# A change to a kernel

A Trainium2 kernel in Tile. Each change is traced through the code before it is run; then its result is given, and at the end why.

## The inputs

From the reference program:

~~~python
D_MODEL = 1024
BATCH = 1
SEQ = 2048
DEPTH = 2
CHUNK = 64
QBLK = 128
HEAD_DIM = 64
NORM_EPS = 1e-6
A_HEADS = 4
A_QK_WIDTH = A_HEADS * 2 * HEAD_DIM
A_VDIM = 2 * HEAD_DIM
A_WIDTH = A_HEADS * A_VDIM
B_HEADS = 8
B_WIDTH = B_HEADS * HEAD_DIM
C_HEADS = 8
C_KV_HEADS = 2
C_GROUP = C_HEADS // C_KV_HEADS
C_WIDTH = C_HEADS * HEAD_DIM
C_KV_WIDTH = C_KV_HEADS * HEAD_DIM
WINDOW = 128
WIN_CHUNKS = WINDOW // CHUNK
D_HEADS = 8
D_WIDTH = D_HEADS * HEAD_DIM
D_LEFT_CHUNKS = 8
D_BAND = (D_LEFT_CHUNKS + 1) * CHUNK
REL_MAX = 256
REL_SIZE = REL_MAX + CHUNK
EVEN_SPLITS = (A_QK_WIDTH, A_QK_WIDTH, A_WIDTH, A_WIDTH, B_WIDTH, B_WIDTH, B_WIDTH, B_WIDTH, B_HEADS)
ODD_SPLITS = (C_WIDTH, C_KV_WIDTH, C_KV_WIDTH, C_WIDTH, D_WIDTH, D_WIDTH, D_WIDTH, D_WIDTH)
P_EVEN = sum(EVEN_SPLITS)
P_ODD = sum(ODD_SPLITS)
MIX_EVEN = A_WIDTH + B_WIDTH
MIX_ODD = C_WIDTH + D_WIDTH
kernel_name = "hybrid_chunk_causal_attn_trunk"
_drawn_inputs = setup_inputs
def setup_inputs(seed: int = 0) -> dict:
    key = jax.random.key(seed)
    ne = (DEPTH + 1) // 2
    no = DEPTH // 2
    ks = jax.random.split(key, 23)
    def nrm(k, shape, s):
        return s * jax.random.normal(k, shape, jnp.float32)
    def gain(k, shape):
        return 1.0 + 0.1 * jax.random.normal(k, shape, jnp.float32)
    return {
        "x": jax.random.normal(ks[0], (BATCH, SEQ, D_MODEL), jnp.float32),
        "even_ln_g": gain(ks[1], (ne, D_MODEL)),
        "even_w_in": nrm(ks[2], (ne, D_MODEL, P_EVEN), D_MODEL ** -0.5),
        "even_w_out": nrm(ks[3], (ne, MIX_EVEN, D_MODEL), MIX_EVEN ** -0.5),
        "a_q_norm_g": gain(ks[4], (ne, HEAD_DIM)),
        "a_k_norm_g": gain(ks[5], (ne, HEAD_DIM)),
        "a_lambda_q1": nrm(ks[6], (ne, HEAD_DIM), 0.1),
        "a_lambda_k1": nrm(ks[7], (ne, HEAD_DIM), 0.1),
        "a_lambda_q2": nrm(ks[8], (ne, HEAD_DIM), 0.1),
        "a_lambda_k2": nrm(ks[9], (ne, HEAD_DIM), 0.1),
        "a_subln_g": gain(ks[10], (ne, A_VDIM)),
        "b_q_norm_g": gain(ks[11], (ne, HEAD_DIM)),
        "b_k_norm_g": gain(ks[12], (ne, HEAD_DIM)),
        "b_forget_bias": 3.0 + nrm(ks[13], (ne, B_HEADS), 0.5),
        "odd_ln_g": gain(ks[14], (no, D_MODEL)),
        "odd_w_in": nrm(ks[15], (no, D_MODEL, P_ODD), D_MODEL ** -0.5),
        "odd_w_out": nrm(ks[16], (no, MIX_ODD, D_MODEL), MIX_ODD ** -0.5),
        "c_q_norm_g": gain(ks[17], (no, HEAD_DIM)),
        "c_k_norm_g": gain(ks[18], (no, HEAD_DIM)),
        "c_sinks": nrm(ks[19], (no, C_HEADS), 0.5),
        "d_q_norm_g": gain(ks[20], (no, HEAD_DIM)),
        "d_k_norm_g": gain(ks[21], (no, HEAD_DIM)),
        "d_rel_bias": nrm(ks[22], (no, D_HEADS, REL_SIZE), 0.5),
    }
def setup_inputs(seed=0):
    import zlib
    import numpy as np
    out = dict(_drawn_inputs(seed))
    spreads = {}
    factors = {'a_lambda_q1': 6.566,
     'a_lambda_k2': 8.0,
     'b_q_norm_g': 5.909,
     'b_k_norm_g': 6.595,
     'odd_ln_g': 2.875,
     'c_q_norm_g': 6.991,
     'c_k_norm_g': 6.98,
     'c_sinks': 8.0,
     'd_q_norm_g': 8.0,
     'd_k_norm_g': 8.0,
     'd_rel_bias': 3.949}
    for name, (base, spread) in spreads.items():
        noise = np.random.default_rng([zlib.crc32(name.encode()), seed]).standard_normal(out[name].shape)
        drawn = base * np.exp(spread * noise) if base else spread * noise
        out[name] = jnp.asarray(drawn.astype(out[name].dtype))
    for name, factor in factors.items():
        out[name] = (out[name] * factor).astype(out[name].dtype)
    return out
~~~

## The kernel

This version passes the check below. Parts that the changes do not touch are left out, as marked.

~~~python
import math
from contextlib import ExitStack
import concourse.bass as bass
import concourse.tile as tile
from concourse import mybir
from concourse._compat import with_exitstack
from concourse.masks import make_identity
F32 = mybir.dt.float32
F32R = mybir.dt.float32r
F16 = mybir.dt.float16
BF16 = mybir.dt.bfloat16
I32 = mybir.dt.int32
# ... lines 13 to 15 left out
P = 128
# ... lines 17 to 19 left out
KB = DM // P
EPS = 1e-6
NEG = -1e30
PSCALE = float(2 ** 14)
class Step:
    def __init__(self, st, x, p, q=None, v=None):
        self.st, self.x, self.p, self.q, self.v = st, x, p, q, v
    def t(self):
        def run():
            for g in [self.st[k] for k in ("fink", "fin") if k in self.st]:
                for _ in g:
                    pass
        return [(0.4, run)]
def merge(streams):
    order = []
    for si, (lo, hi, pieces) in enumerate(streams):
        total = sum(c for c, _ in pieces) or 1.0
        at = 0.0
        for pi, (c, f) in enumerate(pieces):
            order.append((lo + (hi - lo) * (at + 0.5 * c) / total, si, pi, f))
            at += c
    for _, _, _, f in sorted(order, key=lambda o: o[:3]):
        f()
class Trunk:
    def __init__(self, ctx, tc, t):
        self.ctx, self.tc, self.nc, self.t = ctx, tc, tc.nc, t
# ... lines 46 to 52 stand in the diff
        self.sm = pool("sm", 6)
        self.dram = pool("dram", 1, space=bass.MemoryType.DRAM)
        self.pz = pool("pz", 2, space=bass.MemoryType.PSUM)
        self.pS = pool("pS", 2, space=bass.MemoryType.PSUM)
        self.pT = pool("pT", 2, space=bass.MemoryType.PSUM)
        self.pO = pool("pO", 2, space=bass.MemoryType.PSUM)
        self.idf = self.const.tile([P, P], F32, name="idf")
        make_identity(nc, self.idf[:])
        self.idr = self.const.tile([P, P], F32R, name="idr")
        nc.vector.tensor_copy(self.idr[:], self.idf[:])
        self.mhalf = self.const.tile([P, 8], F32, name="mhalf")
        nc.vector.memset(self.mhalf[:], -0.5)
        def dt_(n, s):
            return [self.dram.tile(s, F32, name=f"{n}{b}") for b in range(NT)]
        self.xT = [dt_("xTa", [P, KB * P]), dt_("xTb", [P, KB * P])]
        self.mix = [dt_("mixa", [P, DM]), dt_("mixb", [P, DM])]
        self.x1 = dt_("x1_", [P, DM])
        self.cumd = [self.dram.tile([8, 512], F32, name=f"cumd{i}") for i in range(4)]
    def split(self, hi, lo, src, hi_eng, lo_eng):
        nc = self.nc
        if hi_eng is nc.scalar:
            nc.scalar.activation(hi, src, AF.Copy)
        else:
            hi_eng.tensor_copy(hi, src)
        h = hi.bitcast(F32) if hi.dtype == F32R else hi
        lo_eng.tensor_tensor(out=lo, in0=src, in1=h, op=ALU.subtract)
    def rstd(self, ssq, n, count, tag):
        nc = self.nc
        v = self.sm.tile([P, n], F32, tag=f"v{tag}", name="v")
        nc.vector.tensor_scalar(out=v[:], in0=ssq, scalar1=1.0 / count, scalar2=EPS, op0=ALU.mult, op1=ALU.add)
        y = self.sm.tile([P, n], F32, tag=f"y{tag}", name="y")
        nc.gpsimd.tensor_tensor(out=y[:], in0=v[:], in1=self.mhalf[:, :n], op=ALU.pow)
        q = self.sm.tile([P, n], F32, tag=f"q{tag}", name="q")
        nc.vector.tensor_tensor(out=q[:], in0=y[:], in1=y[:], op=ALU.mult)
        nc.vector.scalar_tensor_tensor(out=q[:], in0=q[:], scalar=-0.5, in1=v[:], op0=ALU.mult, op1=ALU.mult)
        nc.vector.scalar_tensor_tensor(out=y[:], in0=q[:], scalar=1.5, in1=y[:], op0=ALU.add, op1=ALU.mult)
        return y
    def bcast_vec(self, pool, src, n, name, **k):
        v = pool.tile([P, n], F32, name=name, **k)
        self.nc.sync.dma_start(v[:], src.broadcast_to([P, n]))
        return v
    def qk_gain(self, gq, gk, name, scale=0.125):
        nc = self.nc
        a = self.bcast_vec(self.const, gq, 64, name + "q")
        b = self.bcast_vec(self.ap, gk, 64, name + "k", tag="kn", bufs=1)
        nc.vector.scalar_tensor_tensor(out=a[:], in0=a[:], scalar=scale, in1=b[:], op0=ALU.mult, op1=ALU.mult)
        return a
    def load_w(self, src, n=512, ktag=False):
        nc = self.nc
        if ktag:
            w = self.kvp.tile([P, 2, 512], F32R, tag="K", name="wk", bufs=5)
            hi, lo = w[:, 0, :n], w[:, 1, :n]
        elif n == 256:
            w = self.wp.tile([P, 2, 256], F32R, tag="w", name="wkv")
            hi, lo = w[:, 0], w[:, 1]
        else:
            hi = self.wp.tile([P, 512], F32R, tag="w", name="wh")[:, :n]
            lo = self.wp.tile([P, 512], F32R, tag="w", name="wl")[:, :n]
        raw = self.wp.tile([P, 512], F32, tag="wraw", name="wraw", bufs=2)[:, :n]
        nc.sync.dma_start(raw, src)
        self.split(hi, lo, raw, nc.scalar, nc.gpsimd)
        return hi, lo
    def norm_T(self, x, dst):
        nc = self.nc
        ssq = self.sm.tile([P, 1], F32, tag="xss", name="xss")
        xt = self.ap.tile([P, KB, P], F32, tag="pt", name="xnT", bufs=3)
        xf = xt[:].rearrange("p k t -> p (k t)")
        xn = x
        nc.scalar.activation(xf, x[:], AF.Square, accum_out=ssq[:])
        r = self.rstd(ssq[:], 1, DM, "x")
        nc.vector.scalar_tensor_tensor(out=xn[:], in0=x[:], scalar=r[:, 0:1], in1=self.lng[:], op0=ALU.mult, op1=ALU.mult)
        for half in range(2):
            ps = self.pT.tile([P, 512], F32, tag="t", name="psx")
            for i in range(4):
                kb = 4 * half + i
                nc.tensor.transpose(ps[:, P * i:P * i + P], xn[:, P * kb:P * kb + P], self.idf[:])
            o = xf[:, 512 * half:512 * half + 512]
            if half == 0:
                nc.scalar.activation(o, ps[:], AF.Copy)
            else:
                nc.vector.tensor_copy(o, ps[:])
# ... lines 134 to 136 left out
        h = self.xp.tile([P, KB, P], F32R, tag="xh", name="xh")
        l = self.xp.tile([P, KB, P], F32R, tag="xl", name="xl")
        return h, l
    def load_x(self, st, src):
        nc = self.nc
        h, l = st["x"] = self.x_tiles()
        hf, lf = (a[:].rearrange("p k t -> p (k t)") for a in (h, l))
        for i in range(2):
            s = slice(512 * i, 512 * i + 512)
            raw = self.wp.tile([P, 512], F32, tag="xraw", name="xraw", bufs=2)
            nc.sync.dma_start(raw[:], src[:, s])
            self.split(hf[:, s], lf[:, s], raw[:], nc.scalar, nc.gpsimd)
    def proj(self, st, ps, w, n):
        nc = self.nc
        def piece(kb):
            xh, xl = st["x"]
            wh, wl = w[kb]
            nc.tensor.matmul(ps(), xh[:, kb, :], wh, start=(kb == 0), stop=False)
# ... lines 155 to 160 stand in the diff
        sq = ap.tile([P, n, 64], F32, tag="sq", name="sq", bufs=1)
        nc.scalar.activation(sq[:].rearrange("p h d -> p (h d)"), z[:, :n * 64], AF.Square)
        ssq = self.sm.tile([P, n], F32, tag="ssq", name="ssq")
        nc.vector.tensor_reduce(out=ssq[:], in_=sq[:], axis=AX.X, op=ALU.add)
# ... lines 165 to 174 stand in the diff
            khl = ap.tile([P, nk, 2, 64], F32R, tag="khl", name="khl", bufs=1)
            self.split(khl[:, :, 0], khl[:, :, 1], kn[:], nc.vector, nc.gpsimd)
        qhls = []
        for s0 in range(0, nq, 2):
            qhl = ap.tile([P, 2, 2, 2, 64], F32R, tag="qhl", name="qhl", bufs=2)
            src = zn[:, s0:s0 + 2, :].unsqueeze(2).broadcast_to([P, 2, 2, 64])
            nc.scalar.activation(qhl[:, :, 0], src, AF.Copy)
            nc.gpsimd.tensor_tensor(out=qhl[:, :, 1], in0=src, in1=qhl[:, :, 0].bitcast(F32), op=ALU.subtract)
            qhls.append(qhl)
        yield
        if nk:
# ... lines 186 to 192 stand in the diff
            pt = self.pT.tile([P, 2, 2, P], F32R, tag="t", name="ptq")
            for s in range(2):
                for h in range(2):
                    nc.tensor.transpose(pt[:, s, h, :], qhl[:, s, h].rearrange("p a d -> p (a d)"), self.idr[:])
            nc.scalar.activation(qT[:], pt[:].bitcast(F32), AF.Copy)
            qs += [qT[:, 0], qT[:, 1]]
        if nq:
            st["q"] = qs
    def v_triple(self, ps, out, n):
        nc = self.nc
# ... lines 203 to 221 stand in the diff
        cuts = []
        b = kb0
        while b < kb0 + m:
            e = min((b // 4 + 1) * 4, kb0 + m)
            cuts.append((b, e - b))
            b = e
        state = dict(prev=float(3e38), ci=0)
        def piece(i, b, n):
            if i == 0:
                state["mx"] = self.sm.tile([P, 8], F32, tag="mx", name="mx")
            if (b - kb0) // 8 >= len(row_st["rows"]):
                row_st["rows"].append((self.ap.tile([P, 1024], F32, tag="row", name="row", bufs=6), min(8, kb0 + m - b)))
            row = row_st["rows"][-1][0]
            c0 = (b - kb0) % 8 * P if kb0 == 0 else (b - kb0) * P
            ps = self.pS.tile([P, 512], F32, tag="s", name="pss")
            w = n * P
            k = ks[b // 4]
            for j in range(2):
                nc.tensor.matmul(ps[:, :w], q()[:, j, :], k[:, slot, (b % 4) * P:(b % 4) * P + w], start=(j == 0), stop=(j == 1))
            for off, nn, bt in bias(b, n):
                c = state["ci"]
                nc.vector.tensor_tensor_reduce(
                    out=row[:, c0 + off:c0 + off + nn], in0=ps[:, off:off + nn], in1=bt, op0=ALU.add, op1=ALU.min,
                    scale=-scale, scalar=state["prev"], accum_out=state["mx"][:, c:c + 1])
# ... lines 246 to 256 stand in the diff
        for i, (row, hm) in enumerate(rows):
            nc.scalar.activation(row[:, :hm * P], row[:, :hm * P], AF.Exp, scale=-1.0, bias=nmax, accum_out=s[:, i:i + 1])
# ... lines 259 to 264 stand in the diff
        hls = {}
        def tr(gi):
            g = groups[gi]
            n = len(g) * P
            pt = self.pT.tile([P, 512], F32, tag="t", name="ptp")
            for i, it in enumerate(g):
                nc.tensor.transpose(pt[:, P * i:P * i + P], it[0](), self.idf[:])
            hl = hls[gi] = self.ap.tile([P, 2, 512], F16, tag="pt", name="ptb", bufs=3)
            nc.scalar.activation(hl[:, 0, :n], pt[:, :n], AF.Copy, scale=PSCALE)
            nc.vector.scalar_tensor_tensor(out=hl[:, 1, :n], in0=pt[:, :n], scalar=PSCALE, in1=hl[:, 0, :n],
                                           op0=ALU.mult, op1=ALU.subtract)
        def mm(gi):
            hl = hls[gi]
            for i, (_, V, O, first, last) in enumerate(groups[gi]):
                v3 = V.rearrange("p j d -> p (j d)")
                O = O()
                hi = hl[:, 0, P * i:P * i + P]
                lo = hl[:, 1, P * i:P * i + P]
                k = dict(skip_group_check=True)
                if last and not first:
                    nc.tensor.matmul(O[:, :128], lo, v3[:, :128], start=False, stop=False, **k)
                    nc.tensor.matmul(O, hi, v3, start=False, stop=True, **k)
                else:
                    nc.tensor.matmul(O, hi, v3, start=first, stop=False, **k)
                    w = 192 if last else 128
                    nc.tensor.matmul(O[:, :w], lo, v3[:, :w], start=False, stop=last, **k)
        pieces = []
        for gi, g in enumerate(groups):
            pieces.append((0.109 * len(g), lambda gi=gi: tr(gi)))
            if gi:
# ... lines 295 to 308 stand in the diff
        return ks[tb // 4][:, :, (tb % 4) * P:(tb % 4) * P + P]
    def unit_A(self, h, W, X):
        nc, ap = self.nc, self.ap
        slope = float(2.0 ** (-8.0 * (h + 1) / 4))
        ks, vs, steps = [], [], []
        def mk(tb):
            st = {}
            m = tb + 1
            def p():
                def z():
                    if "z" not in st:
                        st["z"] = self.pz.tile([P, 512], F32, tag="z", name="z")
# ... lines 321 to 336 stand in the diff
            def bias(b, n):
                w = n * P
                off = (NT - 1 - tb + b) * P
                if b + n == m:
                    o = [(0, w - P, self.distA[:, off:off + w - P])] if n > 1 else []
                    return o + [(w - P, P, self.diagA[:])]
                return [(0, w, self.distA[:, off:off + w])]
            def q():
# ... lines 345 to 351 stand in the diff
                groups = [(j, min(4, m - j)) for j in range(0, m, 4)]
                def tr(gi):
                    r0, r1 = st["r"]
# ... lines 355 to 362 stand in the diff
                        t1, _ = r1["rows"][gi // 2]
                        n = hm * P
                        nc.vector.scalar_tensor_tensor(out=t0[:, :n], in0=t1[:, :n], scalar=st["cf"][:, 0:1], in1=t0[:, :n], op0=ALU.mult, op1=ALU.add)
                    t0 = r0["rows"][gi // 2][0]
                    c0 = j % 8
                    pt = self.pT.tile([P, 4, P], F32, tag="t", name="ptA")
                    for i in range(cm):
                        nc.tensor.transpose(pt[:, i], t0[:, (c0 + i) * P:(c0 + i + 1) * P], self.idf[:])
                    hl = hls[gi] = ap.tile([P, 4, 2, P], F32R, tag="pt", name="pta", bufs=3)
                    self.split(hl[:, :cm, 0, :], hl[:, :cm, 1, :], pt[:, :cm], nc.scalar, nc.vector)
                def mm(gi):
                    j, cm = groups[gi]
                    for i in range(cm):
                        for vv in range(2):
                            nc.tensor.matmul(st["OT"][:].rearrange("p a b -> p (a b)"), vs[j + i][:, vv, :],
                                             hls[gi][:, i].rearrange("p a b -> p (a b)"),
                                             start=(j + i == 0 and vv == 0), stop=(j + i == tb and vv == 1))
                def end():
                    OT, gate = st["OT"], st["gate"]
                    oT = ap.tile([P, P], F32, tag="oT", name="oT", bufs=2)
                    nc.scalar.activation(oT[:], OT[:, 0], AF.Copy)
                    nc.vector.tensor_tensor(out=oT[:], in0=OT[:, 1], in1=oT[:], op=ALU.add)
                    O = self.pT.tile([P, P], F32, tag="t", name="OA")
                    nc.tensor.transpose(O[:], oT[:], self.idf[:])
                    r0 = self.sm.tile([P, 2], F32, tag="r0", name="r0")
                    nc.vector.reciprocal(r0[:, 0:1], st["r"][0]["s"])
                    sq = ap.tile([P, P], F32, tag="oT", name="osq", bufs=2)
                    nc.scalar.activation(sq[:], O[:], AF.Square, scale=r0[:, 0:1], accum_out=r0[:, 1:2])
                    y = self.rstd(r0[:, 1:2], 1, P, "x")
                    nc.vector.tensor_tensor(out=y[:], in0=y[:], in1=r0[:, 0:1], op=ALU.mult)
                    o = ap.tile([P, P], F32, tag="out", name="out", bufs=2)
                    nc.vector.scalar_tensor_tensor(out=o[:], in0=O[:], scalar=y[:, 0:1], in1=gate[:], op0=ALU.mult, op1=ALU.mult)
# ... lines 395 to 405 left out
    def unit_BD(self, kind, u, W, X):
        nc, ap = self.nc, self.ap
        layer = 0 if kind == "B" else 1
        ks, vs = [], []
        bias_t = {}
        def prep(tb):
            if kind == "B":
                if tb % 4 == 0:
                    for h in range(2):
                        b = bias_t[tb // 4, h] = self.bp.tile([P, 512], F32, tag="bias", name="biasB", bufs=9)
                        nc.sync.dma_start(b[:], self.cumd[tb // 4][2 * u + h:2 * u + h + 1, :].broadcast_to([P, 512]))
            elif tb == 0:
                for h in range(2):
                    bias_t[h] = self.relbias(2 * u + h)
        def mk(tb):
            st = {}
            kb0 = 0 if kind == "B" else max(0, tb - 4)
            m = tb + 1 - kb0
            def p():
                def z():
                    if "z" not in st:
                        st["z"] = self.pz.tile([P, 512], F32, tag="z", name="z")
# ... lines 428 to 441 stand in the diff
                return pieces + [(0.34, post)]
            def bias(h, b, n):
                w = n * P
                if kind == "D":
                    off = (5 - m + b - kb0) * P
                    return [(0, w, bias_t[h][:, off:off + w])]
                t, o = bias_t[b // 4, h], (b % 4) * P
                if b + n < m:
                    return [(0, w, t[:, o:o + w])]
                db = ap.tile([P, P], F32, tag="db", name="db", bufs=2)
                nc.gpsimd.tensor_tensor(out=db[:], in0=t[:, o + w - P:o + w], in1=self.causal[:], op=ALU.add)
                return ([(0, w - P, t[:, o:o + w - P])] if n > 1 else []) + [(w - P, P, db[:])]
            def q():
                st["r"] = [{}, {}]
# ... lines 456 to 462 stand in the diff
                def getO(h):
                    if h not in O:
                        O[h] = self.pO.tile([P, 192], F32, tag="o", name="O")
                    return O[h][:]
                per = []
                for h in range(2):
                    per.append([(lambda h=h, j=j: st["r"][h]["rows"][j // 8][0][:, (j % 8) * P:(j % 8) * P + P],
                                 vs[kb0 + j][:, h], lambda h=h: getO(h), j == 0, j == m - 1) for j in range(m)])
                def fin(h):
                    if h == 0:
                        st["out"] = ap.tile([P, P], F32, tag="out", name="out", bufs=2)
                    self.finish(O[h][:], st["r"][h]["s"], st["gate"][:, 64 * h:64 * h + 64], st["out"][:, 64 * h:64 * h + 64])
                    if h == 1:
                        c0 = 512 + u * P
                        nc.sync.dma_start(self.mix[layer][tb][:, c0:c0 + P], st["out"][:])
                if kind == "B":
# ... lines 479 to 482 left out
    def relbias(self, h):
# ... lines 484 to 487 left out
        b = self.bp.tile([P, 640], F32, tag="biasD", name=f"biasD{h}", bufs=4)
        for i in range(2):
            ps = self.pS.tile([P, 512], F32, tag="s", name="psb")
            nc.tensor.matmul(ps[:, :320], self.anti[:], f[:, 320 * i:320 * i + 320], start=True, stop=True)
            nc.vector.tensor_copy(b[:, 320 * i:320 * i + 320], ps[:, :320])
        nc.vector.memset(b[0:64, 576:640], NEG)
        nc.vector.memset(b[64:128, 0:64], NEG)
        return b
    def unit_C(self, kv, W, Wkv, KV, X):
        nc, ap = self.nc, self.ap
        ks, vs = KV
        def mk(tb):
            st = {}
            kb0 = max(0, tb - 1)
            m = tb + 1 - kb0
            w = m * P
            off = (2 - m) * P
            def p():
                def zf(k):
                    if k not in st:
                        st[k] = self.pz.tile([P, 512], F32, tag="z", name="z")
                    return st[k]
# ... lines 510 to 516 stand in the diff
                        V = self.kvp.tile([P, 2, 3, 64], BF16, tag="V", name="VC", bufs=19)
                        vs.append(V)
                        self.v_triple(z2[:, 128:256], V, 2)
                        next(g)
# ... lines 521 to 530 stand in the diff
            def q():
                def piece(g2):
                    if g2 == 0:
                        st["row"] = ap.tile([P, 4, w], F32, tag="row", name="rowC", bufs=6)
                        st["st"] = self.sm.tile([P, 4, 3], F32, tag="stC", name="stC", bufs=3)
                    row, sst = st["row"], st["st"]
                    ps = self.pS.tile([P, 2, w], F32, tag="s", name="psC")
                    for i in range(2):
                        for b in range(m):
                            if b and (kb0 % 4) != 3:
                                continue
                            n = 1 if (kb0 % 4) == 3 else m
                            k = ks[(kb0 + b) // 4]
                            o = ((kb0 + b) % 4) * P
                            for j in range(2):
                                nc.tensor.matmul(ps[:, i, b * P:(b + n) * P], st["q"][2 * g2 + i][:, j], k[:, kv, o:o + n * P],
                                                 start=(j == 0), stop=(j == 1))
                    for i in range(2):
                        g = 2 * g2 + i
                        hh = 4 * kv + g
                        nc.vector.tensor_tensor_reduce(
                            out=row[:, g], in0=ps[:, i], in1=self.biasC[:, off:off + w], op0=ALU.add, op1=ALU.min,
                            scale=-float(2.0 ** (-8.0 * (hh + 1) / 8)),
                            scalar=self.nsink[:, hh:hh + 1], accum_out=sst[:, g, 0:1])
                        nc.scalar.activation(row[:, g], row[:, g], AF.Exp, scale=-1.0, bias=sst[:, g, 0:1], accum_out=sst[:, g, 1:2])
# ... lines 556 to 561 stand in the diff
                def getO(g):
                    if g // 2 not in O:
                        O[g // 2] = self.pO.tile([P, 2, 192], F32, tag="o", name="OC")
                    return O[g // 2][:, g % 2]
                items = [(lambda g=g, j=j: st["row"][:, g, j * P:j * P + P], vs[kb0 + j][:, kv], lambda g=g: getO(g), j == 0, j == m - 1)
                         for g in range(4) for j in range(m)]
                def fin():
                    out = ap.tile([P, 256], F32, tag="out", name="outC", bufs=2)
                    for g in range(4):
                        self.finish(O[g // 2][:, g % 2], st["st"][:, g, 1:2], st["gate"][:, 64 * g:64 * g + 64], out[:, 64 * g:64 * g + 64])
                    nc.sync.dma_start(self.mix[1][tb][:, kv * 256:kv * 256 + 256], out[:])
                return self.av(items) + [(0.0, fin)]
            return Step(st, lambda: X(st, tb), p, q, v)
        return [mk(tb) for tb in range(NT)]
    def out_proj(self, layer, W, hook, done):
        nc = self.nc
        def mk(tb):
            st = {}
            def x():
# ... lines 581 to 584 left out
                for half in range(2):
                    ps = self.pT.tile([P, 4, P], F32, tag="t", name="psm")
                    for i in range(4):
                        kb = 4 * half + i
                        nc.tensor.transpose(ps[:, i], mx[:, P * kb:P * kb + P], self.idf[:])
                    s = slice(4 * half, 4 * half + 4)
                    self.split(h[:, s], l[:, s], ps[:], nc.scalar, nc.vector)
            def p():
# ... lines 593 to 597 left out
                for n in range(2):
# ... lines 599 to 602 left out
                    def add(n=n):
                        o = st["res"]
                        s = slice(512 * n, 512 * n + 512)
                        nc.vector.tensor_tensor(out=o[:, s], in0=st[n][:], in1=o[:, s], op=ALU.add)
                        if n == 1:
                            done(tb, o)
                    pieces += self.proj(st, z, W[n], 512) + [(0.0, add)]
# ... lines 610 to 612 left out
    def forget(self, tb, xt):
        nc = self.nc
        ps = self.pO.tile([8, P], F32, tag="o", name="psf")
        for kb in range(KB):
            nc.tensor.matmul(ps[:], self.wf[:, kb, :], xt[:, kb, :], start=(kb == 0), stop=(kb == KB - 1))
        if tb % 4 == 0:
            self.fy = self.bp.tile([8, 512], F32, tag="bias", name="fy", bufs=9)
        y = self.fy
        nc.vector.tensor_scalar(out=y[:, tb % 4 * P:tb % 4 * P + P], in0=ps[:], scalar1=self.bf[:, 0:1], scalar2=None, op0=ALU.add)
        if tb % 4 != 3:
            return
        a = self.bp.tile([8, 512], F32, tag="bias", name="fa", bufs=9)
        nc.vector.scalar_tensor_tensor(out=a[:], in0=y[:], scalar=-1.0, in1=y[:], op0=ALU.mult, op1=ALU.max)
        nc.scalar.activation(a[:], a[:], AF.Exp, scale=-1.0)
        nc.scalar.activation(a[:], a[:], AF.Ln, bias=1.0)
        nc.vector.tensor_scalar(out=y[:], in0=y[:], scalar1=0.0, scalar2=None, op0=ALU.min)
        nc.vector.tensor_tensor(out=a[:], in0=a[:], in1=y[:], op=ALU.subtract)
        c = self.bp.tile([8, 512], F32, tag="bias", name="fc", bufs=9)
        nc.vector.tensor_tensor_scan(out=c[:], data0=self.ones8[:].broadcast_to([8, 512]), data1=a[:],
                                     initial=0.0 if self.fprev is None else self.fprev[:, 511:512], op0=ALU.mult, op1=ALU.add)
        self.fprev = c
        nc.sync.dma_start(self.cumd[tb // 4][:], c[:])
    def constants(self):
# ... lines 636 to 640 left out
        self.subg = self.bcast_vec(c, t["a_sub"], P, "subg")
        nc.vector.tensor_scalar(out=self.subg[:], in0=self.subg[:], scalar1=0.8, scalar2=None, op0=ALU.mult)
        lam = c.tile([P, 2], F32, name="lam")
        for i in range(2):
            a = self.bcast_vec(self.ap, t["a_lq"][i], 64, f"lq{i}", tag="vr", bufs=1)
            b = self.bcast_vec(self.ap, t["a_lk"][i], 64, f"lk{i}", tag="ge", bufs=1)
            nc.vector.tensor_tensor(out=a[:], in0=a[:], in1=b[:], op=ALU.mult)
            nc.vector.tensor_reduce(out=lam[:, i:i + 1], in_=a[:], axis=AX.X, op=ALU.add)
        nc.scalar.activation(lam[:], lam[:], AF.Exp)
        self.nlam = c.tile([P, 1], F32, name="nlam")
        nc.vector.tensor_tensor(out=self.nlam[:], in0=lam[:, 1:2], in1=lam[:, 0:1], op=ALU.subtract)
        nc.vector.tensor_scalar(out=self.nlam[:], in0=self.nlam[:], scalar1=-(0.8 - 0.6), scalar2=None, op0=ALU.add)
        self.nsink = self.bcast_vec(c, t["c_sinks"], 8, "nsink")
        nc.vector.tensor_scalar(out=self.nsink[:], in0=self.nsink[:], scalar1=-1.0, scalar2=None, op0=ALU.mult)
        self.islope = c.tile([P, 8], F32, name="islope")
        for i in range(8):
            nc.gpsimd.memset(self.islope[:, i:i + 1], float(2.0 ** (i + 1)))
# ... lines 658 to 668 left out
    def ndist(self, out, base):
        nc = self.nc
        n = out.shape[1]
        for i in range(0, n, 512):
# ... lines 673 to 677 left out
            nc.vector.scalar_tensor_tensor(out=out[:, i:i + w], in0=f[:], scalar=-1.0, in1=f[:], op0=ALU.mult, op1=ALU.min)
# ... lines 679 to 688 left out
    def run(self):
        nc, tc, t = self.nc, self.tc, self.t
        Ws = {}
        def want(key, kb, ktag=False):
            name, i = key
            lst = Ws.setdefault(key, [])
            src = t["wckv"][kb] if name == "wckv" else t[name][i, kb]
            lst.append(self.load_w(src, 256 if name == "wckv" else 512, ktag))
# ... lines 697 to 702 left out
        def X0(st, tb):
# ... lines 704 to 707 left out
            self.split(h[:], l[:], xt[:], nc.scalar, nc.gpsimd)
# ... lines 709 to 723 left out
        nohook = lambda tb: None
        steps += self.out_proj(0, [need(("wo0", 0)), need(("wo0", 1))], nohook, done0)
        s_c = len(steps)
        KV = ([], [])
        steps += self.unit_C(0, need(("wc", 0)), need(("wckv", 0)), KV, X[1])
        steps += self.unit_C(1, need(("wc", 1)), None, KV, X[1])
        s_d = len(steps)
        for u in range(4):
            steps += self.unit_BD("D", u, need(("wd", u)), X[1])
        steps += gap
        s_o1 = len(steps)
        steps += self.out_proj(1, [need(("wo1", 0)), need(("wo1", 1))], nohook, done1)
        def loads(first, key, start, every=1, ktag=(), kbs=range(KB)):
            for i, kb in enumerate(kbs):
                at(first + start + i * every, lambda kb=kb: want(key, kb, kb in ktag))
        for u in range(1, 8):
            loads(16 * (u - 1), ("w0", u), 4)
        loads(16 * 7, ("wo0", 0), 4)
        loads(s_o0 + 1, ("wo0", 1), 0, 0, ktag=(3, 4, 5, 6, 7))
        loads(s_c - 1, ("wckv", 0), 1, 0)
        loads(s_c - 1, ("wc", 0), 1, 0)
        loads(s_c, ("wc", 1), 4)
        loads(s_c + 16, ("wd", 0), 4)
        for u in range(1, 4):
            loads(s_d + 16 * (u - 1), ("wd", u), 4)
        loads(s_d + 48, ("wo1", 0), 4)
        loads(s_o1 + 1, ("wo1", 1), 0, 0, ktag=(3, 4, 5, 6, 7))
        stack = ExitStack()
        def open0():
            self.bp = stack.enter_context(tc.tile_pool(name="b0", bufs=1))
            self.lng = self.bcast_vec(self.const, t["ln0"], DM, "lng", tag="lng", bufs=1)
            self.distA = self.bp.tile([P, SEQ - P], F16, name="distA")
            self.ndist(self.distA[:], SEQ - P)
            self.diagA = self.bp.tile([P, P], F32, name="diagA")
            self.ndist(self.diagA[:], 0)
            nc.vector.memset(self.diagA[0:64, 64:P], NEG)
        def swap():
            self.lng = self.bcast_vec(self.const, t["ln1"], DM, "lng", tag="lng", bufs=1)
        def open1():
            stack.close()
            self.bp = stack.enter_context(tc.tile_pool(name="b1", bufs=1))
            self.biasC = self.bp.tile([P, 256], F32, name="biasC")
# ... lines 766 to 768 left out
            self.anti = self.bp.tile([P, P], F32, name="anti")
# ... lines 770 to 781 left out
def kernel_body(ctx: ExitStack, tc: tile.TileContext, x, ln0, w0, wf, wo0, a_qg, a_kg, a_lq1, a_lk1, a_lq2, a_lk2,
                      a_sub, b_qg, b_kg, bf_bias, ln1, wc, wckv, wd, wo1, c_qg, c_kg, c_sinks, d_qg, d_kg, d_rel, out):
    t = dict(x=x, ln0=ln0, w0=w0, wf=wf, wo0=wo0, a_qg=a_qg, a_kg=a_kg, a_lq=[a_lq1, a_lq2], a_lk=[a_lk1, a_lk2], a_sub=a_sub,
             b_qg=b_qg, b_kg=b_kg, bf_bias=bf_bias, ln1=ln1, wc=wc, wckv=wckv, wd=wd, wo1=wo1, c_qg=c_qg, c_kg=c_kg,
             c_sinks=c_sinks, d_qg=d_qg, d_kg=d_kg, d_rel=d_rel, out=out)
    Trunk(ctx, tc, t).run()
def lay_out(inputs):
# ... lines 789 to 798 left out
    wckv = slab(wo, r(512, 256))
# ... lines 800 to 802 left out
    return {
# ... lines 804 to 807 left out
        "wc": np.stack(wc), "wckv": wckv, "wd": np.stack(wd), "wo1": halves(f["odd_w_out"][0]), "c_qg": f["c_q_norm_g"],
# ... lines 809 to 811 left out
def kernel(**inputs):
# ... lines 813 to 819 left out
    for name, a in lay_out(inputs).items():
        a = _np.ascontiguousarray(a)
        arrays[f"in_{name}_dram"] = a
        args.append(nc.dram_tensor(f"in_{name}_dram", a.shape, _mybir.dt.from_np(a.dtype), kind="ExternalInput").ap())
    args.append(nc.dram_tensor("out_0_dram", (SEQ, DM), F32, kind="ExternalOutput").ap())
# ... lines 825 to 828 left out
~~~

## The check

Each version is built for the chip and then run in the instruction-level simulator with its race detector on. The run must end, and the outputs must be finite and agree with the reference within bounds. A version can fail by a data race, a semaphore race, a deadlock, NaN or inf, wrong values, a read of memory that it has not written, or a refusal by the build. The simulator fills memory that was never written with NaN and refuses most reads of bytes that still belong to an earlier tile. Tile gives a tile its slot at its first write; tiles of one tag take their slots in the order in which the code first writes them, while other ready work may be reordered; a deadlock over slots is found when the kernel is built. The race detector takes semaphore waits and drains, with what follows from them, as order. Queue order serves between TensorE's matmuls and transposes, except in the row-tile case below; on another engine it does not order a compute instruction's write after an earlier compute instruction's read, whatever the distance. It also counts as data races, when nothing orders them, two engines on one PSUM bank and 32-partition quadrant, reads included; two matmuls from different row tiles of one tiling mode into one bank and quadrant; and two Pool instructions in which different Q7 cores both read or both write the same 16 partitions, the cores being counted from each operand's start partition. A wait on an engine's compute instruction covers its earlier compute instructions. Most reads of SBUF or PSUM bytes last written under another tensor's name are refused, padding included.

## Change 1, to the kernel above

~~~diff
--- before.py
+++ after.py
@@ -46,7 +46,7 @@
         nc = self.nc
         pool = lambda name, bufs, **k: ctx.enter_context(tc.tile_pool(name=name, bufs=bufs, **k))
         self.const = pool("const", 1)
-        self.wp = pool("wp", 25)
+        self.wp = pool("wp", 23)
         self.xp = pool("xp", 2)
         self.kvp = pool("kvp", 1)
         self.ap = pool("ap", 1)
@@ -155,6 +155,10 @@
             nc.tensor.matmul(ps(), xh[:, kb, :], wl, start=False, stop=False)
             nc.tensor.matmul(ps(), xl[:, kb, :], wh, start=False, stop=(kb == KB - 1))
         return [(3 * n * 0.42e-3, lambda kb=kb: piece(kb)) for kb in range(KB)]
+    def evac(self, z, n):
+        zs = self.ap.tile([P, 512], F32, tag="zs", name="zs", bufs=3)
+        self.nc.scalar.activation(zs[:, :n], z[:, :n], AF.Copy)
+        return zs
     def qk_prep(self, st, z, nq, nk, gain, kdst, mul=None):
         nc, ap = self.nc, self.ap
         n = nq + nk
@@ -165,10 +169,9 @@
         r = self.rstd(ssq[:], n, 64, "qk")
         if mul is not None:
             nc.vector.tensor_tensor(out=r[:, :nq], in0=r[:, :nq], in1=mul, op=ALU.mult)
-        zn = ap.tile([P, n, 64], F32, tag="zn", name="zn", bufs=2)
         yield
-        nc.vector.tensor_tensor(out=zn[:], in0=z[:, :n * 64].rearrange("p (h d) -> p h d", d=64),
-                                in1=r[:].unsqueeze(2).broadcast_to([P, n, 64]), op=ALU.mult)
+        zn = z[:, :n * 64].rearrange("p (h d) -> p h d", d=64)
+        nc.vector.tensor_tensor(out=zn, in0=zn, in1=r[:].unsqueeze(2).broadcast_to([P, n, 64]), op=ALU.mult)
         if nk:
             kn = ap.tile([P, nk, 64], F32, tag="kn", name="kn", bufs=1)
             nc.gpsimd.tensor_tensor(out=kn[:], in0=zn[:, nq:, :], in1=gain[:, None, :].broadcast_to([P, nk, 64]), op=ALU.mult)
@@ -186,7 +189,7 @@
             pt = self.pT.tile([P, nk, P], F32R, tag="t", name="ptk")
             for s in range(nk):
                 nc.tensor.transpose(pt[:, s, :], khl[:, s].rearrange("p a d -> p (a d)"), self.idr[:])
-            nc.vector.tensor_copy(kdst, pt[:].bitcast(F32))
+            nc.scalar.activation(kdst, pt[:].bitcast(F32), AF.Copy)
         qs = []
         for qhl in qhls:
             qT = ap.tile([P, 2, 2, P], F32R, tag="qT", name="qT", bufs=3)
@@ -203,19 +206,22 @@
         z = ps.rearrange("p (h d) -> p h d", d=64)
         nc.scalar.activation(out[:, :, 0, :], z, AF.Copy)
         r1 = self.ap.tile([P, n, 64], F32, tag="vr", name="vr", bufs=1)
-        nc.vector.tensor_tensor(out=r1[:], in0=z, in1=out[:, :, 0, :], op=ALU.subtract)
+        nc.gpsimd.tensor_tensor(out=r1[:], in0=z, in1=out[:, :, 0, :], op=ALU.subtract)
         nc.vector.tensor_copy(out[:, :, 1, :], r1[:])
         nc.gpsimd.tensor_tensor(out=out[:, :, 2, :], in0=r1[:], in1=out[:, :, 1, :], op=ALU.subtract)
-    def silu(self, ps, n):
-        nc = self.nc
-        e = self.ap.tile([P, n], F32, tag="ge", name="ge", bufs=1)
-        nc.scalar.activation(e[:], ps, AF.Exp, scale=-1.0)
-        nc.vector.tensor_scalar(out=e[:], in0=e[:], scalar1=1.0, scalar2=None, op0=ALU.add)
-        nc.vector.reciprocal(e[:], e[:])
+    def silu(self, z, n, mul):
+        nc = self.nc
         g = self.ap.tile([P, n], F32, tag="gate", name="gate", bufs=4)
-        nc.vector.tensor_tensor(out=g[:], in0=ps, in1=e[:], op=ALU.mult)
+        nc.scalar.activation(g[:], z, AF.Exp, scale=-1.0)
+        nc.gpsimd.tensor_scalar(out=g[:], in0=g[:], scalar1=1.0, scalar2=1.0, op0=ALU.add, op1=ALU.mult)
+        nc.vector.reciprocal(g[:], g[:])
+        if isinstance(mul, float):
+            nc.vector.scalar_tensor_tensor(out=g[:], in0=z, scalar=mul, in1=g[:], op0=ALU.mult, op1=ALU.mult)
+        else:
+            nc.gpsimd.tensor_tensor(out=z, in0=z, in1=mul, op=ALU.mult)
+            nc.gpsimd.tensor_tensor(out=g[:], in0=z, in1=g[:], op=ALU.mult)
         return g
-    def qk_row(self, row_st, q, ks, slot, kb0, m, bias, scale):
+    def qk_row(self, row_st, q, ks, slot, kb0, m, bias, scale, recip):
         nc = self.nc
         pieces = []
         row_st["rows"] = []
@@ -246,11 +252,11 @@
                 state["prev"] = state["mx"][:, c:c + 1]
                 state["ci"] += 1
             if i == len(cuts) - 1:
-                self.exp_row(row_st, state["prev"])
+                self.exp_row(row_st, state["prev"], recip)
         for i, (b, n) in enumerate(cuts):
             pieces.append((2 * max(n * P * 0.42e-3, 0.107), lambda i=i, b=b, n=n: piece(i, b, n)))
         return pieces
-    def exp_row(self, row_st, nmax):
+    def exp_row(self, row_st, nmax, recip):
         nc = self.nc
         s = self.sm.tile([P, 2], F32, tag="rs", name="rs")
         rows = row_st["rows"]
@@ -259,6 +265,8 @@
         if len(rows) == 2:
             nc.vector.tensor_tensor(out=s[:, 0:1], in0=s[:, 0:1], in1=s[:, 1:2], op=ALU.add)
         row_st["s"] = s[:, 0:1]
+        if recip:
+            nc.vector.reciprocal(s[:, 0:1], s[:, 0:1])
     def av(self, items):
         nc = self.nc
         groups = [items[i:i + 4] for i in range(0, len(items), 4)]
@@ -295,14 +303,11 @@
                 pieces.append((0.136 * len(groups[gi - 1]), lambda gi=gi: mm(gi - 1)))
         pieces.append((0.136 * len(groups[-1]), lambda: mm(len(groups) - 1)))
         return pieces
-    def finish(self, O, s, gate, out):
+    def finish(self, O, r, gate, out):
         nc = self.nc
         o = self.sm.tile([P, 64], F32, tag="o64", name="o64", bufs=2)
         nc.vector.tensor_reduce(out=o[:], in_=O.rearrange("p (j d) -> p d j", j=3), axis=AX.X, op=ALU.add)
-        r = self.sm.tile([P, 1], F32, tag="ri", name="ri")
-        nc.vector.tensor_scalar(out=r[:], in0=s, scalar1=PSCALE, scalar2=None, op0=ALU.mult)
-        nc.vector.reciprocal(r[:], r[:])
-        nc.vector.scalar_tensor_tensor(out=out, in0=o[:], scalar=r[:, 0:1], in1=gate, op0=ALU.mult, op1=ALU.mult)
+        nc.vector.scalar_tensor_tensor(out=out, in0=o[:], scalar=r, in1=gate, op0=ALU.mult, op1=ALU.mult)
     def ktile(self, ks, tb):
         if tb % 4 == 0:
             ks.append(self.kvp.tile([P, 2, 512], F32R, tag="K", name="kT", bufs=5))
@@ -321,16 +326,14 @@
                     return st["z"][:]
                 pieces = self.proj(st, z, W, 512)
                 def post():
-                    z = st["z"]
+                    z = self.evac(st["z"], 512)
                     kd = self.ktile(ks, tb)
                     g = self.qk_prep(st, z, 2, 2, self.gA[h], kd)
                     next(g)
                     V = self.kvp.tile([P, 2, P], F32R, tag="V", name="VA", bufs=19)
                     vs.append(V)
-                    self.split(V[:, 0, :], V[:, 1, :], z[:, 256:384], nc.scalar, nc.vector)
-                    gate = self.silu(z[:, 384:512], P)
-                    nc.gpsimd.tensor_tensor(out=gate[:], in0=gate[:], in1=self.subg[:], op=ALU.mult)
-                    st["gate"] = gate
+                    self.split(V[:, 0, :], V[:, 1, :], z[:, 256:384], nc.scalar, nc.gpsimd)
+                    st["gate"] = self.silu(z[:, 384:512], P, self.subg[:])
                     next(g)
                     st["fin"] = g
                 return pieces + [(0.34, post)]
@@ -345,7 +348,7 @@
                 st["r"] = [{}, {}]
                 out = []
                 for c in range(2):
-                    out += self.qk_row(st["r"][c], lambda c=c: st["q"][c], ks, c, 0, m, bias, slope)
+                    out += self.qk_row(st["r"][c], lambda c=c: st["q"][c], ks, c, 0, m, bias, slope, c == 1)
                 return out
             def v():
                 hls = {}
@@ -355,8 +358,7 @@
                     j, cm = groups[gi]
                     if gi == 0:
                         cf = st["cf"] = self.sm.tile([P, 1], F32, tag="cf", name="cf")
-                        nc.vector.reciprocal(cf[:], r1["s"])
-                        nc.vector.tensor_scalar(out=cf[:], in0=cf[:], scalar1=r0["s"], scalar2=self.nlam[:, 0:1], op0=ALU.mult, op1=ALU.mult)
+                        nc.vector.tensor_scalar(out=cf[:], in0=r1["s"], scalar1=r0["s"], scalar2=self.nlam[:, 0:1], op0=ALU.mult, op1=ALU.mult)
                         st["OT"] = self.pO.tile([P, 2, P], F32, tag="o", name="OT")
                     if gi % 2 == 0:
                         t0, hm = r0["rows"][gi // 2]
@@ -428,14 +430,14 @@
                     return st["z"][:]
                 pieces = self.proj(st, z, W, 512)
                 def post():
-                    z = st["z"]
+                    z = self.evac(st["z"], 512)
                     kd = self.ktile(ks, tb)
                     g = self.qk_prep(st, z, 2, 2, self.gB if kind == "B" else self.gD, kd)
                     next(g)
                     V = self.kvp.tile([P, 2, 3, 64], BF16, tag="V", name="V", bufs=19)
                     vs.append(V)
                     self.v_triple(z[:, 256:384], V, 2)
-                    st["gate"] = self.silu(z[:, 384:512], P)
+                    st["gate"] = self.silu(z[:, 384:512], P, 1.0 / PSCALE)
                     next(g)
                     st["fin"] = g
                     prep(tb)
@@ -456,7 +458,7 @@
                 out = []
                 for h in range(2):
                     out += self.qk_row(st["r"][h], lambda h=h: st["q"][h], ks, h, kb0, m,
-                                       lambda b, n, h=h: bias(h, b, n), 1.0)
+                                       lambda b, n, h=h: bias(h, b, n), 1.0, True)
                 return out
             def v():
                 O = {}
@@ -510,7 +512,7 @@
                 pieces = []
                 if Wkv is not None:
                     def post2():
-                        z2 = st["zk"]
+                        z2 = self.evac(st["zk"], 256)
                         kd = self.ktile(ks, tb)
                         g = self.qk_prep(st, z2, 0, 2, self.gC, kd)
                         next(g)
@@ -521,10 +523,10 @@
                         st["fink"] = g
                     pieces = self.proj(st, lambda: zf("zk")[:, :256], Wkv, 256) + [(0.11, post2)]
                 def post():
-                    z = st["z"]
+                    z = self.evac(st["z"], 512)
                     g = self.qk_prep(st, z, 4, 0, self.gC, None, self.islope[:, 4 * kv:4 * kv + 4])
                     next(g)
-                    st["gate"] = self.silu(z[:, 256:512], 256)
+                    st["gate"] = self.silu(z[:, 256:512], 256, 1.0 / PSCALE)
                     next(g)
                     st["fin"] = g
                 return pieces + self.proj(st, lambda: zf("z")[:], W, 512) + [(0.45, post)]
@@ -556,6 +558,7 @@
                         nc.scalar.activation(sst[:, g, 2:3], self.nsink[:, hh:hh + 1], AF.Exp, scale=-1.0, bias=sst[:, g, 0:1])
                     if g2 == 1:
                         nc.vector.tensor_tensor(out=sst[:, :, 1:2], in0=sst[:, :, 1:2], in1=sst[:, :, 2:3], op=ALU.add)
+                        nc.vector.reciprocal(sst[:, :, 1:2], sst[:, :, 1:2])
                 return [(0.44, lambda: piece(0)), (0.44, lambda: piece(1))]
             def v():
                 O = {}
~~~

### Trace

1. The diff in order.
- `self.wp`: 25 to 23 bufs, the default for tag `w`.
- New `evac`: ACT copies PSUM `z` into SBUF tag `zs`, 3 slots of 2048 B.
- `qk_prep`: tag `zn` is dropped and the multiply runs in place on `z`.
- K evacuation from `ptk` moves from Vector to ACT.
- `v_triple`: the first subtract moves to Pool.
- `silu(z, n, mul)`: tag `ge` leaves it, exp goes straight into `gate`, the add moves to Pool, and `mul` is folded in.
- `qk_row`/`exp_row`: a `recip` flag inverts `s` in place.
- `finish`: takes `r`; tag `ri` goes.
- `unit_A`: evac, Pool split, gate with `subg`, and `cf` from the inverted s1.
- `unit_BD` and `unit_C`: evac, gate scaled by `1.0 / PSCALE`, and `recip` or a reciprocal of `sst[:, :, 1:2]`.

2. Space per partition. `zs` adds 6144 B. Freed are `w` 2 × 2048 = 4096 B, `zn` 2 × 1024 = 2048 B, and `ge` 1024 B down to the 256 B that `constants` still uses, so 768 B. The net is -768 B, with small `ri` savings besides. Space does not grow.

3. Does 23 still cover the weights that must be live together? `load_w` with n=512 and no ktag takes two `w` tiles per kb (`wh`, `wl`), so 16 slots for KB = 1024/128 = 8. With n=256 it takes one tile (`wkv`, also `tag="w"`) per kb, so 8 slots. With ktag it takes none.
- Units of layer 0: one key is 16 slots. The next key's early loads take 7 more and the rest wait until the old key ends at step 16; nothing in the old unit needs them. This fits.
- `wo0`: 16 for half 0, and half 1 has `ktag=(3, 4, 5, 6, 7)`, so kb 0..2 take 6. The sum is 22, within 23. `wo1` is the same.
- Start of `unit_C(0, need(("wc", 0)), need(("wckv", 0)), ...)`: both keys are loaded at s_c-1+1 with `every` 0 and no ktag. `wckv` takes 8 and `wc 0` takes 16, so 24. The old 25 covered this, while 23 does not.

4. Does a slot come free for the 24th tile? In tag order the `wckv` tiles come first (8), then wh0, wl0, ... wh7, wl7. Even with every `wo0` slot released, the 23 slots hold 8 wkv tiles and wh0..wh7 plus wl0..wl6. The one left is `wl` of kb=7. Its first write is the Pool subtract in `split`, and it needs one of those 23 released. Every wkv tile is read by `self.proj(st, lambda: zf("zk")[:, :256], Wkv, 256)` at each tb from 0 to 15. Every `wc 0` tile is read by `self.proj(st, lambda: zf("z")[:], W, 512)` at each tb from 0 to 15. So no slot is released before tb=15 has been projected.

5. Could the scheduler run the `Wkv` projections ahead to tb=15, releasing wkv tiles without `wl` 7? Both `zk` and `z` come from `self.pz.tile([P, 512], F32, tag="z")`, which has 2 slots, first written in code order: zk0, z0, zk1, z1, zk2.
- zk0 takes slot 0. z0 takes slot 1 at its kb=0 matmul.
- z0's kb=7 piece contains `nc.tensor.matmul(ps(), xh[:, kb, :], wl, ...)`, which waits for `wl` 7. Its evac reads the finished bank, so z0 keeps slot 1.
- zk1 can reuse slot 0 once zk0 is evacuated. z1 can then follow into slot 0 once zk1 is read, but it needs `wl` 7 as well, and it now holds slot 0.
- zk2 has no slot, and with it every `Wkv` projection from tb=2 to tb=15 is blocked.
The cycle is: `wl` 7 needs a release at tb=15; tb=15 needs PSUM slots; these need z0 and z1 evacuated; those need `wl` 7. Reordering other ready work does not open it.

6. Might hidden lines thin out the loads? `want`, `load_w` and `loads` are printed: `wckv` gets 256 and `ktag` False for all eight kb. The unprinted helpers `at` and `need` place and look up loads. Even if they placed `wc 0` kb=7 later, its `wl` would still have to be live beside the other 23 tiles at tb=0's projection.

7. Pool operands. The Trainium skill's page on PSUM says that GpSimd cannot touch PSUM. Every Pool op added reads `z` or `z2`, and each comes from `zs = self.ap.tile(...)` in SBUF through `evac` (A, BD, C post and post2). `self.subg` and `g` are in SBUF too. These are legal.

8. In-place `zn`. It covers columns 0:n*64. In A and BD that is 0:256, with V at 256:384 and the gate at 384:512. In C it is 0:256 and the gate is 256:512. In post2 nq=0 and n=2 cover 0:128, with V at 128:256. They are disjoint. The square reads the same columns before the in-place multiply, and Tile's tracking orders that write after the read. `evac(st["zk"], 256)` writes exactly the columns read.

9. `zs` lifetime. The second `next(g)` finishes every `zn` reader (kn, qhl); what `fin` runs afterwards reads only khl and qhl. Three slots do not lock.

10. Values. A: `cf` = (1/s1)·s0·nlam as before, while row 0 keeps plain `s` (`c == 1` is False), which `end` inverts. BD: 1/s times a gate carrying 1/PSCALE equals the former 1/(s·PSCALE). C: the sink is added before the reciprocal, and `fin` reads the inverse. Gate: z·mul/(1+exp(-z)) in both branches. The values hold.

11. Weighing. Operands, ranges and arithmetic hold. The one fault is the slot count at the start of `unit_C(0)`: 24 `w` tiles must be live together and 23 exist, with a closed cycle through the two `pz` slots. It does not depend on the schedule and should be found while the kernel is built, before any instruction is simulated. The forecast is a deadlock over slots.

Verdict before the run: it deadlocks (chance of passing: 4 in 100).

### Result

The version deadlocked.

~~~text
DeadlockException: Deadlock detected!
Tile xh_27005 (needed by I-27009, InstActivation from kernel.py::74) is waiting for a slot of tag 'xh' (without tag= or offset=, a tile's tag is its name) of pool 'xp' (bufs=2); all of that tag's slots are held by xh_26801, xh_26891.
Tile xraw_27138 (needed by I-27139, InstDMACopy from kernel.py::147) is waiting for a slot of tag 'xraw' (without tag= or offset=, a tile's tag is its name) of pool 'wp' (bufs=2); all of that tag's slots are held by xraw_27007, xraw_27011.
Tile z_27066 (needed by I-27067, InstMatmult from kernel.py::154) is waiting for a slot of tag 'z' (without tag= or offset=, a tile's tag is its name) of pool 'pz' (bufs=2); all of that tag's slots are held by z_26953, z_27015.
Tile wraw_27490 (needed by I-27491, InstDMACopy from kernel.py::112) is waiting for a slot of tag 'wraw' (without tag= or offset=, a tile's tag is its name) of pool 'wp' (bufs=2); all of that tag's slots are held by wraw_26797, wraw_27295.
Tile wl_26796 (needed by I-26800, InstTensorTensor from kernel.py::78) is waiting for a slot of tag 'w' of pool 'wp' (bufs=23); all of that tag's slots are held by wh_26753, wh_26759, wh_26765, wh_26771, wh_26777, wh_26783, wh_26789, wh_26795, wkv_26713, wkv_26718, wkv_26723, wkv_26728, wkv_26733, wkv_26738, wkv_26743, wkv_26748, wl_26754, wl_26760, wl_26766, wl_26772, wl_26778, wl_26784, wl_26790.
If the tiles on a line above must be live at the same time, raise bufs= for their tag or give some of them another tag.
  line 828, in kernel: with _tile.TileContext(nc, schedule_with_timeline_sim=True) as tc:
~~~

## Trying a fix

Steps 3 to 5 found it: `wl_26796` is the 24th `w` tile, the holders being 8 `wkv`, 8 `wh` and 7 `wl`; `z_27066` is the blocked PSUM tile. Tag `K` has a spare fifth slot during `unit_C`, so one `wc` pair can go there.

~~~diff
--- before.py
+++ after.py
@@ -745,5 +745,5 @@
         loads(s_o0 + 1, ("wo0", 1), 0, 0, ktag=(3, 4, 5, 6, 7))
         loads(s_c - 1, ("wckv", 0), 1, 0)
-        loads(s_c - 1, ("wc", 0), 1, 0)
+        loads(s_c - 1, ("wc", 0), 1, 0, ktag=(7,))
         loads(s_c, ("wc", 1), 4)
         loads(s_c + 16, ("wd", 0), 4)
~~~

The opening of `unit_C` now needs 8 + 14 = 22 of the 23 `w` slots. Tag `K` holds one `wk` beside the four key tiles shared by both C units, exactly 5; the `wk` waits only for `wo0` and is released after the first C unit. Space is unchanged. The new risk is that full `K` tag, or a later fault that the deadlock hid; the evacuation, ranges and arithmetic look sound. Chance of passing: 87 in 100.

The patched version passed the check.

The run confirms that the count closes and that the deadlock hid no second fault that the check reports; the patched version was not run on a chip. The patch cures the fault for the check: `wl` of the last `wc` pair no longer needs a 24th slot. It keeps all of the change and gives up the spare `K` slot while the first C unit runs. That the `wk` is released after that unit rests partly on the left-out `need`.

## Why change 1 failed

The rule is the one stated for Tile: a tile holds its slot from its first write until its last use, so a tag needs as many slots as it has tiles live together. Both weight sets are reread in all 16 blocks, so their counts add up. Before the change, `self.wp = pool("wp", 25)` left one slot over.

On a chip. The build stops while the instructions are being ordered, so no program exists and nothing reaches a chip.

On a chip. The build stops while the instructions are being ordered, so no program exists and nothing reaches a chip.

The trace in hindsight. The forecast was right. Steps 3 and 4 decided it, and both hold.

Step 5 has one false link: "z1 can then follow into slot 0 once zk1 is read". `evac` gives every copy the one tag `zs`, whose tiles are first written in code order. The copy of z0 comes before that of zk1 and cannot run, so zk1 is not read and z1 gets no slot. Likely the two `z` holders are z0 and zk1, and the waiter is z1. The step also left out the two `xh` slots, which block the third block as well. The cycle stands either way.

Step 7 is wrong that every added Pool op reads `z` or `z2`: the add in `silu` reads only `g`. As the step says, `g` is in SBUF, so its conclusion holds.

The message settles step 6's doubt about the unprinted `at` and `need`. The patched version passed, which bears out the count and steps 7 to 10 as far as the check reaches.

To carry over. When `bufs` of a shared tag is cut, count the tiles that must be live together at every phase, mainly where two weight sets load at once and are reread in each block. Then check whether other tags' slots, here `xh`, `z` and `zs`, stop work from running ahead to release them.
